# A change to a kernel

A Trainium2 kernel in Tile. Each change is traced through the code before it is run; then its result is given, and at the end why.

## The inputs

From the reference program:

~~~python
D_MODEL = 1024
BATCH = 1
SEQ = 1024
DEPTH = 1
W_BRANCH = D_MODEL
N_BRANCH = 3
POOL_WINDOWS = (2, 4, 8, 16)
N_POOL_GROUPS = len(POOL_WINDOWS)
POOL_GROUP = W_BRANCH // N_POOL_GROUPS
SHORT_CONV = 3
CONFORMER_CONV = 31
LN_EPS = 1e-5
ALPHA = (2 * DEPTH) ** 0.25
BETA = (8 * DEPTH) ** -0.25
SPLIT_SIZES = (
    W_BRANCH, W_BRANCH,
    W_BRANCH, W_BRANCH, W_BRANCH, W_BRANCH,
    W_BRANCH, W_BRANCH, W_BRANCH,
    N_BRANCH * D_MODEL,
)
IN_COLS = int(sum(SPLIT_SIZES))
SPLIT_IDX = [int(v) for v in np.cumsum(SPLIT_SIZES)[:-1]]
kernel_name = "gated_parallel_pool_shortconv_conformer_trunk"
_drawn_inputs = setup_inputs
def setup_inputs(seed: int = 0) -> dict:
    key = jax.random.key(seed)
    ks = jax.random.split(key, 20)
    L, D, W = DEPTH, D_MODEL, W_BRANCH
    n = lambda k, shp, s: jax.random.normal(k, shp, jnp.float32) * s
    return {
        "x": n(ks[0], (BATCH, SEQ, D), 1.0),
        "c": n(ks[1], (BATCH, D), 1.0),
        "w_ada": n(ks[2], (L, D, 3 * D), 0.5 * D ** -0.5),
        "b_ada": n(ks[3], (L, 3 * D), 0.02),
        "w_in": n(ks[4], (L, D, IN_COLS), D ** -0.5),
        "b_in": n(ks[5], (L, IN_COLS), 0.02),
        "pool_w": n(ks[6], (L, N_POOL_GROUPS, POOL_GROUP, POOL_GROUP), POOL_GROUP ** -0.5),
        "pool_scale": 1.0 + n(ks[7], (L, W), 0.1),
        "sc_w": n(ks[8], (L, SHORT_CONV, W), SHORT_CONV ** -0.5),
        "sc_b": n(ks[9], (L, W), 0.02),
        "cf_w": n(ks[10], (L, CONFORMER_CONV, W), CONFORMER_CONV ** -0.5),
        "cf_b": n(ks[11], (L, W), 0.02),
        "cf_ln_g": 1.0 + n(ks[12], (L, W), 0.05),
        "cf_ln_b": n(ks[13], (L, W), 0.02),
        "w_branch": n(ks[14], (L, N_BRANCH, W, D), BETA * W ** -0.5),
        "w_out": n(ks[15], (L, D, D), BETA * D ** -0.5),
        "ln_g": 1.0 + n(ks[16], (L, D), 0.05),
        "ln_b": n(ks[17], (L, D), 0.02),
    }
def setup_inputs(seed=0):
    import zlib
    import numpy as np
    out = dict(_drawn_inputs(seed))
    spreads = {}
    factors = {'b_ada': 8.0,
     'b_in': 8.0,
     'pool_scale': 8.0,
     'sc_b': 64.0,
     'cf_w': 2.97,
     'cf_b': 24.2,
     'cf_ln_g': 44.42,
     'cf_ln_b': 64.0,
     'ln_b': 2.881}
    for name, (base, spread) in spreads.items():
        noise = np.random.default_rng([zlib.crc32(name.encode()), seed]).standard_normal(out[name].shape)
        drawn = base * np.exp(spread * noise) if base else spread * noise
        out[name] = __import__('jax').numpy.asarray(drawn.astype(out[name].dtype))
    for name, factor in factors.items():
        out[name] = (out[name] * factor).astype(out[name].dtype)
    return out
~~~

## The kernel

This version passes the check below.

~~~python
from collections import deque
from contextlib import ExitStack
import concourse.bass as bass
import concourse.tile as tile
from concourse import mybir
from concourse._compat import with_exitstack
from concourse.masks import make_identity
F32 = mybir.dt.float32
F32R = mybir.dt.float32r
AF = mybir.ActivationFunctionType
ALU = mybir.AluOpType
PSUM = bass.MemoryType.PSUM
DRAM = bass.MemoryType.DRAM
P = 128
D = 1024
S = 1024
NT = D // P
HALF = 512
EPS = 1e-5
ALPHA = 2.0 ** 0.25
WINDOWS = (2, 4, 8, 16)
K31 = 31
BIG_SLOTS = 43
RAW_BUFS = 2
SPLIT_BUFS = 5
TAPS = 3
C_AV, C_AG, C_BB, C_BC, C_BH, C_BG, C_CA, C_CB, C_CG, C_M = (i * D for i in range(10))
@with_exitstack
def kernel_body(
    ctx: ExitStack,
    tc: tile.TileContext,
    x, c, w_ada, b_ada, w_in, b_in, pool_w, pool_scale, sc_w, sc_b,
    cf_w, cf_b, cf_ln_g, cf_ln_b, w_branch, w_out, ln_g, ln_b,
    out,
):
    nc = tc.nc
    x, out = x[0], out[0]
    w_ada, w_in, w_branch, w_out = w_ada[0], w_in[0], w_branch[0], w_out[0]
    const = ctx.enter_context(tc.tile_pool(name="const", bufs=1))
    big = ctx.enter_context(tc.tile_pool(name="big", bufs=BIG_SLOTS))
    wraw = ctx.enter_context(tc.tile_pool(name="wraw", bufs=RAW_BUFS))
    wspl = ctx.enter_context(tc.tile_pool(name="wspl", bufs=SPLIT_BUFS))
    small = ctx.enter_context(tc.tile_pool(name="small", bufs=4))
    ps_main = ctx.enter_context(tc.tile_pool(name="ps_main", bufs=3, space=PSUM))
    ps_misc = ctx.enter_context(tc.tile_pool(name="ps_misc", bufs=2, space=PSUM))
    dram = ctx.enter_context(tc.tile_pool(name="dram", bufs=1, space=DRAM))
    def slot(name, dt=F32):
        return big.tile([P, D], dt, tag="big", name=name)
    def main_ps(name):
        return ps_main.tile([P, D], F32, tag="main", name=name)
    def misc_ps(name):
        return ps_misc.tile([P, HALF], F32, tag="misc", name=name)
    def f32(ap):
        return ap.bitcast(F32)
    marks = {}
    def after(late, early):
        tc.add_manual_dep(
            late.ins, early.ins.name,
            mybir.DependencyInfo(mybir.DependencyClass.NoSync, mybir.DependencyReason.DATA),
            reason="slot order",
        )
        return late
    def split(hi, lo, src, mark=None):
        first = nc.scalar.activation(hi, src, AF.Identity)
        if mark is not None:
            after(first, mark)
        nc.vector.tensor_tensor(out=lo, in0=src, in1=f32(hi), op=ALU.subtract)
    def mm3(ps, wh, wl, rh, rl, start, stop):
        nc.tensor.matmul(ps, wl, rh, start=start, stop=False)
        nc.tensor.matmul(ps, wh, rl, start=False, stop=False)
        nc.tensor.matmul(ps, wh, rh, start=False, stop=stop)
    ident = const.tile([P, P], F32, name="ident")
    make_identity(nc, ident)
    ones = const.tile([P, P], F32, name="ones")
    nc.gpsimd.memset(ones, 1.0)
    mean_w = const.tile([P, P], F32, name="mean_w")
    nc.gpsimd.memset(mean_w, 1.0 / D)
    mean_r = const.tile([P, P], F32R, name="mean_r")
    nc.vector.tensor_copy(out=mean_r, in_=mean_w)
    neg_half = const.tile([P, NT], F32, name="neg_half")
    nc.gpsimd.memset(neg_half, -0.5)
    inv_cnt = const.tile([P, 16], F32, name="inv_cnt")
    for t in range(16):
        nc.gpsimd.memset(inv_cnt[:, t : t + 1], 1.0 / (t + 1))
    def rows_of(vec):
        return vec.rearrange("(r p) -> r p", p=P)
    def columns(name, parts, q, cols=None):
        n = sum(a.shape[0] for a in parts)
        rows = slot(f"{name}_rows")[:n, :P]
        at = 0
        for a in parts:
            q.dma_start(out=rows[at : at + a.shape[0], :], in_=a)
            at += a.shape[0]
        if cols is None:
            cols = const.tile([P, n], F32, name=name)
        ps = misc_ps(f"{name}_ps")
        nc.tensor.transpose(ps[:, :n], rows, ident[:n, :n])
        nc.vector.tensor_copy(out=cols, in_=ps[:, :n])
        return cols
    ada_cols = columns("ada_cols", [rows_of(c[0]), rows_of(b_ada[0][: 2 * D])], nc.scalar)
    c_sig = const.tile([P, NT], F32, name="c_sig")
    nc.scalar.activation(c_sig, ada_cols[:, :NT], AF.Sigmoid)
    c_act = const.tile([P, NT], F32, name="c_act")
    nc.vector.tensor_mul(c_act, ada_cols[:, :NT], c_sig)
    u_hi = [slot(f"uh{k}", F32R) for k in range(NT)]
    u_lo = [slot(f"ul{k}", F32R) for k in range(NT)]
    def rstd_of(name, var, n=1):
        r = small.tile([P, n], F32, tag=f"rstd{n}", name=name)
        nc.vector.tensor_scalar_add(r, var, EPS)
        nc.gpsimd.tensor_tensor(out=r, in0=r, in1=neg_half[:, :n], op=ALU.pow)
        return r
    def stats_of(name, t):
        st = small.tile([P, 2, 6], F32, tag="st", name=f"st_{name}")
        for h in range(2):
            nc.vector.bn_stats(out=st[:, h, :], in_=t[:, h * HALF : (h + 1) * HALF])
        mv = small.tile([P, 2], F32, tag="mv", name=f"mv_{name}")
        nc.vector.bn_aggr(out=mv, in_=st.rearrange("p a b -> p (a b)"))
        return mv
    xn = []
    def ln0(i):
        t = slot(f"x{i}")
        nc.sync.dma_start(out=t, in_=x[i * P : (i + 1) * P, :])
        mv = stats_of(f"x{i}", t)
        r = rstd_of(f"r{i}", mv[:, 1:2])
        nmr = small.tile([P, 1], F32, tag="nmr", name=f"nmr{i}")
        nc.vector.tensor_scalar(
            out=nmr, in0=mv[:, 0:1], scalar1=r, scalar2=-1.0, op0=ALU.mult, op1=ALU.mult
        )
        nc.scalar.activation(t, t, AF.Identity, bias=nmr, scale=r)
        xn.append(t)
    def ada_load(k):
        raw = []
        for s in range(2):
            lo = s * D + k * P
            t = slot(f"ada{s}_{k}").rearrange("p (k c) -> p k c", c=P)
            nc.sync.dma_start(out=t, in_=w_ada[:, lo : lo + P].rearrange("(k p) c -> p k c", p=P))
            raw.append(t)
        return raw
    def ada_mod(k, raw):
        ps = misc_ps(f"mod{k}")
        for s in range(2):
            acc = small.tile([P, P], F32, tag="acc", name=f"acc{k}_{s}", bufs=2)
            nc.scalar.activation(acc, raw[s][:, 0, :], AF.Identity, scale=c_act[:, 0:1])
            for kk in range(1, NT):
                nc.vector.scalar_tensor_tensor(
                    out=acc, in0=raw[s][:, kk, :], scalar=c_act[:, kk : kk + 1], in1=acc,
                    op0=ALU.mult, op1=ALU.add,
                )
            nc.tensor.matmul(ps[:, s : s + 1], acc, ones[:, 0:1], start=True, stop=True)
        mod = small.tile([P, 2], F32, tag="mod", name=f"mod{k}", bufs=8)
        b = ada_cols[:, NT:].rearrange("p (s k) -> p s k", s=2)[:, :, k]
        nc.vector.tensor_add(mod, ps[:, :2], b)
        nc.vector.tensor_scalar_add(mod[:, 1:2], mod[:, 1:2], 1.0)
        return mod
    def make_u(k, h, mod):
        ps = misc_ps(f"tr{k}_{h}")
        for i in range(4):
            nc.tensor.transpose(
                ps[:, i * P : (i + 1) * P], xn[4 * h + i][:, k * P : (k + 1) * P], ident
            )
        sl = slice(h * HALF, (h + 1) * HALF)
        t = slot(f"ut{k}_{h}")[:, :HALF]
        nc.scalar.activation(t, ps, AF.Identity, bias=mod[:, 0:1], scale=mod[:, 1:2])
        nc.vector.tensor_copy(out=u_hi[k][:, sl], in_=t)
        nc.vector.tensor_tensor(
            out=u_lo[k][:, sl], in0=t, in1=f32(u_hi[k][:, sl]), op=ALU.subtract
        )
    class Job:
        def __init__(self, name, src, rhs, after, run=None):
            self.name, self.src, self.rhs, self.after = name, src, rhs, after
            self.run_own = run
        def load(self):
            self.raw = wraw.tile([P, D], F32, tag="raw", name=f"raw_{self.name}")
            n = self.src.shape[0] // P
            width = n * self.src.shape[1]
            self.width = width
            nc.sync.dma_start(
                out=self.raw[:, :width].rearrange("p (k c) -> p k c", k=n),
                in_=self.src.rearrange("(k p) c -> p k c", p=P),
            )
        def split(self):
            self.w = []
            for at in range(0, self.width, HALF):
                w = wspl.tile([P, 2, HALF], F32R, tag="w", name=f"w_{self.name}_{at}")
                split(w[:, 0], w[:, 1], self.raw[:, at : at + HALF])
                self.w.append(w)
        def run(self):
            if self.run_own is not None:
                self.run_own(self.w)
                return
            ps = main_ps(f"ps_{self.name}")
            rh, rl = self.rhs()
            for k in range(NT):
                w, ks = self.w[k // 4], slice(k % 4 * P, (k % 4 + 1) * P)
                for h in range(2):
                    sl = slice(h * HALF, (h + 1) * HALF)
                    mm3(
                        ps[:, sl], w[:, 0, ks], w[:, 1, ks],
                        rh[k][:, sl], rl[k][:, sl], k == 0, k == NT - 1,
                    )
            self.after(ps)
    jobs = []
    def proj(col, after):
        jobs.append(
            Job(f"p{col}", w_in[:, col : col + P], lambda: (u_hi, u_lo), after)
        )
    def bias(col):
        return bin_cols[:, col // P : col // P + 1]
    def silu(name, ps, col):
        t = slot(name)
        nc.scalar.activation(t, ps, AF.Sigmoid, bias=bias(col))
        nc.vector.scalar_tensor_tensor(
            out=t, in0=ps, scalar=bias(col), in1=t, op0=ALU.add, op1=ALU.mult
        )
        return t
    def split_slots(name, src, mark=None):
        hi, lo = slot(f"{name}h", F32R), slot(f"{name}l", F32R)
        split(hi, lo, src, mark)
        return hi, lo
    conv_todo = deque()
    conv = {"n": 0, "sum": None}
    h_dram = [dram.tile([P, S], F32, name=f"h_dram{j}") for j in range(NT)]
    def c_pair(j):
        keep = {}
        def after_b(ps):
            col = C_CB + j * P
            keep["s"] = slot(f"cs{j}")
            nc.scalar.activation(keep["s"], ps, AF.Sigmoid, bias=bias(col))
        def after_a(ps):
            col = C_CA + j * P
            g = keep["s"]
            nc.vector.scalar_tensor_tensor(
                out=g, in0=ps, scalar=bias(col), in1=g, op0=ALU.add, op1=ALU.mult
            )
            conv_todo.append([j, g, None, 0])
        proj(C_CB + j * P, after_b)
        proj(C_CA + j * P, after_a)
    def conv_step(n):
        while n > 0 and conv_todo:
            item = conv_todo[0]
            j, g, h, s = item
            w = cfw_cols[:, (K31 - 1 - s) * NT + j : (K31 - 1 - s) * NT + j + 1]
            if s == 0:
                h = item[2] = slot(f"h{j}")
                nc.scalar.activation(h, g, AF.Identity, bias=vec("cf_b", j), scale=w)
            else:
                nc.vector.scalar_tensor_tensor(
                    out=h[:, s:], in0=g[:, : S - s], scalar=w, in1=h[:, s:],
                    op0=ALU.mult, op1=ALU.add,
                )
                n -= 1
            item[3] = s + 1
            if s == K31 - 1:
                conv_todo.popleft()
                if conv["sum"] is None:
                    conv["sum"] = slot("hsum")
                    nc.vector.tensor_copy(out=conv["sum"], in_=h)
                else:
                    nc.vector.tensor_add(conv["sum"], conv["sum"], h)
                nc.gpsimd.dma_start(out=h_dram[j], in_=h)
                conv["n"] += 1
    pooled, pps, y = {}, {}, {}
    def a_v(ct):
        col = C_AV + ct * P
        def after(ps):
            w = WINDOWS[ct // 2]
            v = slot(f"v{ct}")
            nc.scalar.activation(v, ps, AF.Identity, bias=bias(col))
            s, step = v, 1
            while step < w:
                n = slot(f"s{ct}_{step}")
                nc.scalar.copy(n[:, :step], s[:, :step])
                nc.vector.tensor_add(n[:, step:], s[:, step:], s[:, : S - step])
                s, step = n, 2 * step
            head = small.tile([P, 16], F32, tag="head", name=f"head{ct}", bufs=2)
            nc.vector.tensor_mul(head[:, : w - 1], s[:, : w - 1], inv_cnt[:, : w - 1])
            nc.vector.scalar_tensor_tensor(
                out=s, in0=s, scalar=1.0 / w, in1=v, op0=ALU.mult, op1=ALU.subtract
            )
            nc.vector.tensor_sub(s[:, : w - 1], head[:, : w - 1], v[:, : w - 1])
            pooled[ct] = split_slots(f"pool{ct}", s)
        proj(col, after)
    sg_a = {}
    def a_g(ct):
        col = C_AG + ct * P
        def after(ps):
            sg_a[ct] = silu(f"sga{ct}", ps, col)
        proj(col, after)
    def a_pool(g):
        def run(w):
            wv = w[0].rearrange("p s (i o) -> p s i o", i=2)
            for o in range(2):
                ct = 2 * g + o
                ps = main_ps(f"pool_ps{ct}")
                for i in range(2):
                    for h in range(2):
                        sl = slice(h * HALF, (h + 1) * HALF)
                        ph, pl = pooled[2 * g + i]
                        mm3(
                            ps[:, sl], wv[:, 0, i, o * P : (o + 1) * P],
                            wv[:, 1, i, o * P : (o + 1) * P], ph[:, sl], pl[:, sl], i == 0, i == 1,
                        )
                t = sg_a.pop(ct)
                nc.vector.scalar_tensor_tensor(
                    out=t, in0=ps, scalar=vec("pool_scale", ct), in1=t, op0=ALU.mult, op1=ALU.mult
                )
                y[ct] = split_slots(f"ya{ct}", t)
        jobs.append(Job(f"pool{g}", pool_w[0][g], None, None, run=run))
    def b_tile(ct):
        keep = {}
        def after_c(ps):
            keep["c"] = slot(f"bc{ct}")
            nc.scalar.activation(keep["c"], ps, AF.Identity, bias=bias(C_BC + ct * P))
        def after_h(ps):
            g = keep["c"]
            nc.vector.scalar_tensor_tensor(
                out=g, in0=ps, scalar=bias(C_BH + ct * P), in1=g, op0=ALU.add, op1=ALU.mult
            )
            a = keep["a"] = slot(f"ba{ct}")
            nc.scalar.activation(
                a, g, AF.Identity, bias=vec("sc_b", ct), scale=vec("sc_w", 2 * NT + ct)
            )
            for s in (1, 2):
                nc.vector.scalar_tensor_tensor(
                    out=a[:, s:], in0=g[:, : S - s], scalar=vec("sc_w", (2 - s) * NT + ct),
                    in1=a[:, s:], op0=ALU.mult, op1=ALU.add,
                )
        def after_b(ps):
            a = keep["a"]
            nc.vector.scalar_tensor_tensor(
                out=a, in0=ps, scalar=bias(C_BB + ct * P), in1=a, op0=ALU.add, op1=ALU.mult
            )
        def after_g(ps):
            a = keep["a"]
            t = silu(f"bg{ct}", ps, C_BG + ct * P)
            nc.vector.tensor_mul(t, t, a)
            y[ct] = split_slots(f"yb{ct}", t)
        proj(C_BC + ct * P, after_c)
        proj(C_BH + ct * P, after_h)
        proj(C_BB + ct * P, after_b)
        proj(C_BG + ct * P, after_g)
    def c_norm():
        while conv_todo:
            conv_step(K31)
        hs = conv["sum"]
        sh, sl_ = split_slots("hsum", hs, marks["z"])
        ps = main_ps("mean_ps")
        for h in range(2):
            sl = slice(h * HALF, (h + 1) * HALF)
            nc.tensor.matmul(ps[:, sl], mean_r, sl_[:, sl], start=True, stop=False)
            nc.tensor.matmul(ps[:, sl], mean_r, sh[:, sl], start=False, stop=True)
        mean = slot("mean")
        nc.scalar.copy(mean, ps)
        hs = []
        q = None
        for j in range(NT):
            t = slot(f"hc{j}")
            after(nc.sync.dma_start(out=t, in_=h_dram[j]), marks["z"])
            nc.vector.tensor_sub(t, t, mean)
            sq = slot(f"sq{j}")
            nc.scalar.activation(sq, t, AF.Square)
            if q is None:
                q = sq
            else:
                nc.vector.tensor_add(q, q, sq)
            hs.append(t)
        vps = misc_ps("var_ps")
        for i in range(NT):
            nc.tensor.matmul(
                vps[:, i : i + 1], q[:, i * P : (i + 1) * P], mean_w[:, 0:1], start=True, stop=True
            )
        r = rstd_of("c_rstd", vps[:, :NT], NT)
        ps = main_ps("rstd_ps")
        dgs = slot("diag")
        for i in range(NT):
            dg = dgs[:, i * P : (i + 1) * P]
            nc.vector.tensor_scalar_mul(dg, ident, r[:, i : i + 1])
            nc.tensor.matmul(ps[:, i * P : (i + 1) * P], ones, dg, start=True, stop=True)
        rb = slot("rstd_b")
        nc.scalar.copy(rb, ps)
        return hs, rb
    c_state = {}
    def c_g(ct):
        def after(ps):
            if ct == 0:
                c_state["h"], c_state["r"] = c_norm()
            hs, rb = c_state["h"], c_state["r"]
            sg = silu(f"cg{ct}", ps, C_CG + ct * P)
            n = hs[ct]
            nc.vector.tensor_mul(n, n, rb)
            s2 = slot(f"cw{ct}")
            lnb, lng = vec("cf_ln_b", ct), vec("cf_ln_g", ct)
            nc.scalar.activation(s2, n, AF.Sigmoid, bias=lnb, scale=lng)
            nc.scalar.activation(n, n, AF.Identity, bias=lnb, scale=lng)
            nc.vector.tensor_mul(n, n, s2)
            nc.vector.tensor_mul(n, n, sg)
            y[ct] = split_slots(f"yc{ct}", n)
        proj(C_CG + ct * P, after)
    m, m_hi, m_lo = {}, {}, {}
    def merge(b):
        gates = {}
        def gate(d):
            col = C_M + b * D + d * P
            def after(ps):
                gates[d] = slot(f"g{b}_{d}")
                marks["u_done"] = nc.scalar.activation(gates[d], ps, AF.Sigmoid, bias=bias(col))
            proj(col, after)
        def z(d):
            def after(ps):
                g = gates.pop(d)
                nc.vector.tensor_mul(g, ps, g)
                if b == 0:
                    m[d] = g
                    return
                marks["z"] = nc.vector.tensor_add(m[d], m[d], g)
            jobs.append(
                Job(
                    f"z{b}_{d}", w_branch[b][:, d * P : (d + 1) * P],
                    lambda: ([y[k][0] for k in range(NT)], [y[k][1] for k in range(NT)]), after,
                )
            )
        gate(0)
        gate(1)
        for d in range(NT):
            z(d)
            if d + 2 < NT:
                gate(d + 2)
    N_BRANCH = 3
    c_pair(0)
    for g in range(4):
        a_v(2 * g)
        a_v(2 * g + 1)
        a_g(2 * g)
        a_g(2 * g + 1)
        a_pool(g)
        if g % 2 == 1:
            c_pair((g + 1) // 2)
    n0 = len(jobs)
    merge(0)
    tail = jobs[n0:]
    del jobs[n0:]
    for i, job in enumerate(tail):
        jobs.append(job)
        if i == 7:
            c_pair(3)
    c_pair(4)
    for ct in range(NT):
        b_tile(ct)
        if ct in (2, 5, 7):
            c_pair({2: 5, 5: 6, 7: 7}[ct])
    merge(1)
    for ct in range(NT):
        c_g(ct)
    n_c = len(jobs)
    merge(2)
    jobs[0].load()
    mods = {}
    raws = {}
    for i in range(4):
        ln0(i)
    for k in range(NT):
        raws[k] = ada_load(k)
        if k < 4:
            ln0(4 + k)
        if k == 1:
            jobs[0].split()
            jobs[1].load()
        if k == 3:
            jobs[1].split()
            jobs[2].load()
        mods[k] = ada_mod(k, raws[k])
        make_u(k, 0, mods[k])
        if k >= 3:
            for kk in [k - 3] if k < NT - 1 else range(k - 3, NT):
                make_u(kk, 1, mods[kk])
    sh, sc = rows_of, None
    bin_cols = columns("bin_cols", [rows_of(b_in[0])], nc.gpsimd)
    names = [
        ("pool_scale", rows_of(pool_scale[0])),
        ("sc_w", sc_w[0].rearrange("j (r p) -> (j r) p", p=P)),
        ("sc_b", rows_of(sc_b[0])),
        ("cf_b", rows_of(cf_b[0])),
        ("cf_ln_g", rows_of(cf_ln_g[0])),
        ("cf_ln_b", rows_of(cf_ln_b[0])),
    ]
    vec_cols = columns("vec_cols", [a for _, a in names], nc.gpsimd)
    base, at = {}, 0
    for n, a in names:
        base[n] = at
        at += a.shape[0]
    def vec(n, i):
        return vec_cols[:, base[n] + i : base[n] + i + 1]
    cfw = cf_w[0].rearrange("j (r p) -> (j r) p", p=P)
    nr = K31 * NT // 2
    cfw_cols = const.tile([P, 2 * nr], F32, name="cfw_cols")
    for i in range(2):
        sl = slice(i * nr, (i + 1) * nr)
        columns(f"cfw{i}", [cfw[sl, :]], nc.gpsimd, cfw_cols[:, sl])
    final = {}
    gate_dram = dram.tile([1, D], F32, name="gate_dram")
    def gate_row(kk):
        raw = wraw.tile([P, D], F32, tag="raw", name=f"rawg{kk}")
        nc.sync.dma_start(out=raw, in_=w_ada[kk * P : (kk + 1) * P, 2 * D :])
        if kk == 0:
            final["acc"] = slot("gacc")
            nc.scalar.activation(final["acc"], raw, AF.Identity, scale=c_act[:, 0:1])
            return
        acc = final["acc"]
        nc.vector.scalar_tensor_tensor(
            out=acc, in0=raw, scalar=c_act[:, kk : kk + 1], in1=acc, op0=ALU.mult, op1=ALU.add
        )
        if kk == NT - 1:
            row = slot("gate_row")[0:1, :]
            nc.gpsimd.dma_start(out=row, in_=b_ada[0:1, 2 * D :])
            for h in range(2):
                sl = slice(h * HALF, (h + 1) * HALF)
                ps = misc_ps(f"gate_ps{h}")
                nc.tensor.matmul(ps[0:1, :], ones[:, 0:1], acc[:, sl], start=True, stop=True)
                nc.vector.tensor_add(row[:, sl], row[:, sl], ps[0:1, :])
            nc.gpsimd.dma_start(out=gate_dram, in_=row)
    wo = {}
    def gate_load():
        final["gate"] = slot("gate_b")
        after(nc.sync.dma_start(out=final["gate"], in_=gate_dram[0].partition_broadcast(P)), marks["u_done"])
    def wout_prep(k):
        raw = wraw.tile([P, D], F32, tag="raw", name=f"rawo{k}")
        after(nc.sync.dma_start(out=raw, in_=w_out[k * P : (k + 1) * P, :]), marks["u_done"])
        nc.vector.tensor_mul(raw, raw, final["gate"])
        wo[k] = split_slots(f"wo{k}", raw)
    for i in range(2):
        if not hasattr(jobs[i], "raw"):
            jobs[i].load()
        if not hasattr(jobs[i], "w"):
            jobs[i].split()
    n_jobs = len(jobs)
    for i, job in enumerate(jobs):
        if i + 2 < n_jobs and not hasattr(jobs[i + 2], "raw"):
            jobs[i + 2].load()
        if i + 1 < n_jobs and not hasattr(jobs[i + 1], "w"):
            jobs[i + 1].split()
        job.run()
        conv_step(TAPS)
        if 6 <= i < 6 + NT:
            gate_row(i - 6)
        if i == n_jobs - 3:
            gate_load()
            for d in range(NT - 2):
                m_hi[d], m_lo[d] = split_slots(f"m{d}", m[d])
        if i >= n_jobs - 2:
            d = i - n_jobs + NT
            m_hi[d], m_lo[d] = split_slots(f"m{d}", m[d])
        if i >= n_jobs - 3:
            for k in ((0, 1), (2, 3, 4), (5, 6, 7))[i - n_jobs + 3]:
                wout_prep(k)
    g_b, b_b = slot("ln_g_b"), slot("ln_b_b")
    after(nc.gpsimd.dma_start(out=g_b, in_=ln_g[0].partition_broadcast(P)), marks["z"])
    after(nc.gpsimd.dma_start(out=b_b, in_=ln_b[0].partition_broadcast(P)), marks["z"])
    for i in range(NT):
        ts_ = slice(i * P, (i + 1) * P)
        xt = slot(f"xr{i}")
        after(nc.sync.dma_start(out=xt, in_=x[ts_, :]), marks["z"])
        ps = main_ps(f"out_ps{i}")
        st = small.tile([P, 2, 6], F32, tag="st", name=f"st_o{i}")
        for h in range(2):
            sl = slice(h * HALF, (h + 1) * HALF)
            for k in range(NT):
                mm3(
                    ps[:, sl], m_hi[k][:, ts_], m_lo[k][:, ts_],
                    wo[k][0][:, sl], wo[k][1][:, sl], k == 0, k == NT - 1,
                )
            nc.vector.scalar_tensor_tensor(
                out=xt[:, sl], in0=xt[:, sl], scalar=ALPHA, in1=ps[:, sl], op0=ALU.mult, op1=ALU.add
            )
            nc.vector.bn_stats(out=st[:, h, :], in_=xt[:, sl])
        mv = small.tile([P, 2], F32, tag="mv", name=f"mv_o{i}")
        nc.vector.bn_aggr(out=mv, in_=st.rearrange("p a b -> p (a b)"))
        r = rstd_of(f"ro{i}", mv[:, 1:2])
        for h in range(2):
            sl = slice(h * HALF, (h + 1) * HALF)
            nc.vector.scalar_tensor_tensor(
                out=xt[:, sl], in0=xt[:, sl], scalar=mv[:, 0:1], in1=g_b[:, sl],
                op0=ALU.subtract, op1=ALU.mult,
            )
            nc.vector.scalar_tensor_tensor(
                out=xt[:, sl], in0=xt[:, sl], scalar=r, in1=b_b[:, sl], op0=ALU.mult, op1=ALU.add
            )
            nc.sync.dma_start(out=out[ts_, sl], in_=xt[:, sl])
_INS = [
    "x", "c", "w_ada", "b_ada", "w_in", "b_in", "pool_w", "pool_scale", "sc_w", "sc_b",
    "cf_w", "cf_b", "cf_ln_g", "cf_ln_b", "w_branch", "w_out", "ln_g", "ln_b",
]
_OUTS = [((1, S, D), "float32")]
def kernel(**inputs):
    import numpy as _np
    import concourse.bacc as _bacc
    import concourse.tile as _tile
    from concourse import mybir as _mybir
    from concourse.bass_utils import run_bass_kernel_spmd as _run
    nc = _bacc.Bacc("TRN2", target_bir_lowering=False, num_devices=1)
    arrays, args = {}, []
    for name in _INS:
        a = _np.ascontiguousarray(inputs[name])
        arrays[f"in_{name}_dram"] = a
        args.append(nc.dram_tensor(f"in_{name}_dram", a.shape, _mybir.dt.from_np(a.dtype), kind="ExternalInput").ap())
    for i, (shape, dtype) in enumerate(_OUTS):
        dt = _mybir.dt.from_np(_np.dtype(dtype))
        args.append(nc.dram_tensor(f"out_{i}_dram", shape, dt, kind="ExternalOutput").ap())
    with _tile.TileContext(nc) as tc:
        kernel_body(tc, *args)
    r = _run(nc, [arrays], core_ids=[0])
    return r.results[0]["out_0_dram"]
~~~

## The check

Each version is built for the chip and then run in the instruction-level simulator with its race detector on. The run must end, and the outputs must be finite and agree with the reference within bounds. A version can fail by a data race, a semaphore race, a deadlock, NaN or inf, wrong values, a read of memory that it has not written, or a refusal by the build. The simulator fills memory that was never written with NaN and refuses most reads of bytes that still belong to an earlier tile. Tile gives a tile its slot at its first write; tiles of one tag take their slots in the order in which the code first writes them, while other ready work may be reordered; a deadlock over slots is found when the kernel is built.

## Change 1, to the kernel above

~~~diff
--- before.py
+++ after.py
@@ -20,10 +20,15 @@
 ALPHA = 2.0 ** 0.25
 WINDOWS = (2, 4, 8, 16)
 K31 = 31
+def HI_ACT(k, h):
+    return True
 BIG_SLOTS = 43
 RAW_BUFS = 2
 SPLIT_BUFS = 5
-TAPS = 3
+TAPS = 4
+PAIR_EVERY = 6
+C_STAGE = 4
+C_YS = (0, 1, 1, 2, 3, 3, 4, 5)
 C_AV, C_AG, C_BB, C_BC, C_BH, C_BG, C_CA, C_CB, C_CG, C_M = (i * D for i in range(10))
 @with_exitstack
 def kernel_body(
@@ -60,10 +65,8 @@
             reason="slot order",
         )
         return late
-    def split(hi, lo, src, mark=None):
-        first = nc.scalar.activation(hi, src, AF.Identity)
-        if mark is not None:
-            after(first, mark)
+    def split(hi, lo, src):
+        nc.scalar.activation(hi, src, AF.Identity)
         nc.vector.tensor_tensor(out=lo, in0=src, in1=f32(hi), op=ALU.subtract)
     def mm3(ps, wh, wl, rh, rl, start, stop):
         nc.tensor.matmul(ps, wl, rh, start=start, stop=False)
@@ -102,6 +105,8 @@
     nc.scalar.activation(c_sig, ada_cols[:, :NT], AF.Sigmoid)
     c_act = const.tile([P, NT], F32, name="c_act")
     nc.vector.tensor_mul(c_act, ada_cols[:, :NT], c_sig)
+    ada_b = ada_cols[:, NT:]
+    nc.vector.tensor_scalar_add(ada_b[:, NT:], ada_b[:, NT:], 1.0)
     u_hi = [slot(f"uh{k}", F32R) for k in range(NT)]
     u_lo = [slot(f"ul{k}", F32R) for k in range(NT)]
     def rstd_of(name, var, n=1):
@@ -128,30 +133,33 @@
         )
         nc.scalar.activation(t, t, AF.Identity, bias=nmr, scale=r)
         xn.append(t)
+    ada_src = w_ada.rearrange("(k p) (s d) -> p s k d", p=P, s=3)
     def ada_load(k):
         raw = []
-        for s in range(2):
-            lo = s * D + k * P
-            t = slot(f"ada{s}_{k}").rearrange("p (k c) -> p k c", c=P)
-            nc.sync.dma_start(out=t, in_=w_ada[:, lo : lo + P].rearrange("(k p) c -> p k c", p=P))
-            raw.append(t)
+        for q in range(2):
+            t = slot(f"ada{q}_{k}").rearrange("p (s k c) -> p s k c", s=2, c=P)
+            for s in range(2):
+                nc.sync.dma_start(
+                    out=t[:, s], in_=ada_src[:, s, 4 * q : 4 * q + 4, k * P : (k + 1) * P]
+                )
+            raw += [t[:, :, i, :] for i in range(4)]
         return raw
     def ada_mod(k, raw):
         ps = misc_ps(f"mod{k}")
+        acc = small.tile([P, 2, P], F32, tag="acc", name=f"acc{k}", bufs=2)
+        nc.scalar.activation(acc, raw[0], AF.Identity, scale=c_act[:, 0:1])
+        for kk in range(1, NT):
+            nc.vector.scalar_tensor_tensor(
+                out=acc, in0=raw[kk], scalar=c_act[:, kk : kk + 1], in1=acc,
+                op0=ALU.mult, op1=ALU.add,
+            )
         for s in range(2):
-            acc = small.tile([P, P], F32, tag="acc", name=f"acc{k}_{s}", bufs=2)
-            nc.scalar.activation(acc, raw[s][:, 0, :], AF.Identity, scale=c_act[:, 0:1])
-            for kk in range(1, NT):
-                nc.vector.scalar_tensor_tensor(
-                    out=acc, in0=raw[s][:, kk, :], scalar=c_act[:, kk : kk + 1], in1=acc,
-                    op0=ALU.mult, op1=ALU.add,
-                )
-            nc.tensor.matmul(ps[:, s : s + 1], acc, ones[:, 0:1], start=True, stop=True)
+            nc.tensor.matmul(ps[:, s : s + 1], acc[:, s], ones[:, 0:1], start=True, stop=True)
         mod = small.tile([P, 2], F32, tag="mod", name=f"mod{k}", bufs=8)
-        b = ada_cols[:, NT:].rearrange("p (s k) -> p s k", s=2)[:, :, k]
+        b = ada_b.rearrange("p (s k) -> p s k", s=2)[:, :, k]
         nc.vector.tensor_add(mod, ps[:, :2], b)
-        nc.vector.tensor_scalar_add(mod[:, 1:2], mod[:, 1:2], 1.0)
         return mod
+    ut = {}
     def make_u(k, h, mod):
         ps = misc_ps(f"tr{k}_{h}")
         for i in range(4):
@@ -159,9 +167,14 @@
                 ps[:, i * P : (i + 1) * P], xn[4 * h + i][:, k * P : (k + 1) * P], ident
             )
         sl = slice(h * HALF, (h + 1) * HALF)
-        t = slot(f"ut{k}_{h}")[:, :HALF]
+        if h == 0:
+            ut[k] = slot(f"ut{k}")
+        t = ut[k][:, sl]
         nc.scalar.activation(t, ps, AF.Identity, bias=mod[:, 0:1], scale=mod[:, 1:2])
-        nc.vector.tensor_copy(out=u_hi[k][:, sl], in_=t)
+        if HI_ACT(k, h):
+            nc.scalar.activation(u_hi[k][:, sl], t, AF.Identity)
+        else:
+            nc.vector.tensor_copy(out=u_hi[k][:, sl], in_=t)
         nc.vector.tensor_tensor(
             out=u_lo[k][:, sl], in0=t, in1=f32(u_hi[k][:, sl]), op=ALU.subtract
         )
@@ -169,8 +182,12 @@
         def __init__(self, name, src, rhs, after, run=None):
             self.name, self.src, self.rhs, self.after = name, src, rhs, after
             self.run_own = run
-        def load(self):
-            self.raw = wraw.tile([P, D], F32, tag="raw", name=f"raw_{self.name}")
+        def load(self, first=False):
+            self.first = first
+            if first:
+                self.raw = slot(f"raw_{self.name}")
+            else:
+                self.raw = wraw.tile([P, D], F32, tag="raw", name=f"raw_{self.name}")
             n = self.src.shape[0] // P
             width = n * self.src.shape[1]
             self.width = width
@@ -181,24 +198,31 @@
         def split(self):
             self.w = []
             for at in range(0, self.width, HALF):
-                w = wspl.tile([P, 2, HALF], F32R, tag="w", name=f"w_{self.name}_{at}")
+                name = f"w_{self.name}_{at}"
+                if self.first:
+                    w = slot(name, F32R).rearrange("p (s c) -> p s c", s=2)
+                else:
+                    w = wspl.tile([P, 2, HALF], F32R, tag="w", name=name)
                 split(w[:, 0], w[:, 1], self.raw[:, at : at + HALF])
                 self.w.append(w)
+        def part(self, k, h):
+            if not hasattr(self, "ps"):
+                self.ps = main_ps(f"ps_{self.name}")
+            rh, rl = self.rhs()
+            w, ks = self.w[k // 4], slice(k % 4 * P, (k % 4 + 1) * P)
+            sl = slice(h * HALF, (h + 1) * HALF)
+            mm3(
+                self.ps[:, sl], w[:, 0, ks], w[:, 1, ks], rh[k][:, sl], rl[k][:, sl], k == 0, k == NT - 1,
+            )
         def run(self):
             if self.run_own is not None:
-                self.run_own(self.w)
+                self.run_own(self.w[0])
                 return
-            ps = main_ps(f"ps_{self.name}")
-            rh, rl = self.rhs()
-            for k in range(NT):
-                w, ks = self.w[k // 4], slice(k % 4 * P, (k % 4 + 1) * P)
-                for h in range(2):
-                    sl = slice(h * HALF, (h + 1) * HALF)
-                    mm3(
-                        ps[:, sl], w[:, 0, ks], w[:, 1, ks],
-                        rh[k][:, sl], rl[k][:, sl], k == 0, k == NT - 1,
-                    )
-            self.after(ps)
+            if not hasattr(self, "ps"):
+                for k in range(NT):
+                    for h in range(2):
+                        self.part(k, h)
+            self.after(self.ps)
     jobs = []
     def proj(col, after):
         jobs.append(
@@ -213,9 +237,9 @@
             out=t, in0=ps, scalar=bias(col), in1=t, op0=ALU.add, op1=ALU.mult
         )
         return t
-    def split_slots(name, src, mark=None):
+    def split_slots(name, src):
         hi, lo = slot(f"{name}h", F32R), slot(f"{name}l", F32R)
-        split(hi, lo, src, mark)
+        split(hi, lo, src)
         return hi, lo
     conv_todo = deque()
     conv = {"n": 0, "sum": None}
@@ -259,6 +283,8 @@
                     nc.vector.tensor_add(conv["sum"], conv["sum"], h)
                 nc.gpsimd.dma_start(out=h_dram[j], in_=h)
                 conv["n"] += 1
+                if conv["n"] == NT:
+                    c_mean()
     pooled, pps, y = {}, {}, {}
     def a_v(ct):
         col = C_AV + ct * P
@@ -288,7 +314,6 @@
         proj(col, after)
     def a_pool(g):
         def run(w):
-            wv = w[0].rearrange("p s (i o) -> p s i o", i=2)
             for o in range(2):
                 ct = 2 * g + o
                 ps = main_ps(f"pool_ps{ct}")
@@ -296,9 +321,9 @@
                     for h in range(2):
                         sl = slice(h * HALF, (h + 1) * HALF)
                         ph, pl = pooled[2 * g + i]
+                        ws = slice((2 * i + o) * P, (2 * i + o + 1) * P)
                         mm3(
-                            ps[:, sl], wv[:, 0, i, o * P : (o + 1) * P],
-                            wv[:, 1, i, o * P : (o + 1) * P], ph[:, sl], pl[:, sl], i == 0, i == 1,
+                            ps[:, sl], w[:, 0, ws], w[:, 1, ws], ph[:, sl], pl[:, sl], i == 0, i == 1,
                         )
                 t = sg_a.pop(ct)
                 nc.vector.scalar_tensor_tensor(
@@ -339,65 +364,62 @@
         proj(C_BH + ct * P, after_h)
         proj(C_BB + ct * P, after_b)
         proj(C_BG + ct * P, after_g)
-    def c_norm():
-        while conv_todo:
-            conv_step(K31)
-        hs = conv["sum"]
-        sh, sl_ = split_slots("hsum", hs, marks["z"])
+    c_state = {}
+    def c_mean():
+        sh, sl_ = split_slots("hsum", conv["sum"])
         ps = main_ps("mean_ps")
         for h in range(2):
             sl = slice(h * HALF, (h + 1) * HALF)
             nc.tensor.matmul(ps[:, sl], mean_r, sl_[:, sl], start=True, stop=False)
             nc.tensor.matmul(ps[:, sl], mean_r, sh[:, sl], start=False, stop=True)
-        mean = slot("mean")
-        nc.scalar.copy(mean, ps)
-        hs = []
-        q = None
-        for j in range(NT):
-            t = slot(f"hc{j}")
-            after(nc.sync.dma_start(out=t, in_=h_dram[j]), marks["z"])
-            nc.vector.tensor_sub(t, t, mean)
-            sq = slot(f"sq{j}")
-            nc.scalar.activation(sq, t, AF.Square)
-            if q is None:
-                q = sq
-            else:
-                nc.vector.tensor_add(q, q, sq)
-            hs.append(t)
+        c_state["mean"] = slot("mean")
+        nc.scalar.copy(c_state["mean"], ps)
+    def c_load(j):
+        t = slot(f"hc{j}")
+        after(nc.sync.dma_start(out=t, in_=h_dram[j]), marks["z"])
+        c_state[j] = t
+    def c_square(j):
+        t = c_state[j]
+        nc.vector.tensor_sub(t, t, c_state["mean"])
+        sq = slot(f"sq{j}")
+        nc.scalar.activation(sq, t, AF.Square)
+        if j == 0:
+            c_state["q"] = sq
+        else:
+            nc.vector.tensor_add(c_state["q"], c_state["q"], sq)
+    def c_rstd():
+        q = c_state["q"]
         vps = misc_ps("var_ps")
         for i in range(NT):
             nc.tensor.matmul(
                 vps[:, i : i + 1], q[:, i * P : (i + 1) * P], mean_w[:, 0:1], start=True, stop=True
             )
-        r = rstd_of("c_rstd", vps[:, :NT], NT)
+        c_state["rstd"] = rstd_of("c_rstd", vps[:, :NT], NT)
+    def c_spread():
         ps = main_ps("rstd_ps")
-        dgs = slot("diag")
         for i in range(NT):
-            dg = dgs[:, i * P : (i + 1) * P]
-            nc.vector.tensor_scalar_mul(dg, ident, r[:, i : i + 1])
+            dg = small.tile([P, 2, P], F32, tag="acc", name=f"diag{i}", bufs=2)[:, 0]
+            nc.vector.tensor_scalar_mul(dg, ident, c_state["rstd"][:, i : i + 1])
             nc.tensor.matmul(ps[:, i * P : (i + 1) * P], ones, dg, start=True, stop=True)
-        rb = slot("rstd_b")
-        nc.scalar.copy(rb, ps)
-        return hs, rb
-    c_state = {}
+        c_state["rb"] = slot("rstd_b")
+        nc.scalar.copy(c_state["rb"], ps)
+    def c_scale(ct):
+        nc.vector.tensor_mul(c_state[ct], c_state[ct], c_state["rb"])
+    def c_y(ct):
+        n, sg = c_state[ct], c_state["sg", ct]
+        lnb, lng = vec("cf_ln_b", ct), vec("cf_ln_g", ct)
+        s2 = slot(f"cw{ct}")
+        nc.scalar.activation(s2, n, AF.Sigmoid, bias=lnb, scale=lng)
+        nc.scalar.activation(n, n, AF.Identity, bias=lnb, scale=lng)
+        nc.vector.tensor_mul(n, n, s2)
+        nc.vector.tensor_mul(n, n, sg)
+        y[ct] = split_slots(f"yc{ct}", n)
     def c_g(ct):
         def after(ps):
-            if ct == 0:
-                c_state["h"], c_state["r"] = c_norm()
-            hs, rb = c_state["h"], c_state["r"]
-            sg = silu(f"cg{ct}", ps, C_CG + ct * P)
-            n = hs[ct]
-            nc.vector.tensor_mul(n, n, rb)
-            s2 = slot(f"cw{ct}")
-            lnb, lng = vec("cf_ln_b", ct), vec("cf_ln_g", ct)
-            nc.scalar.activation(s2, n, AF.Sigmoid, bias=lnb, scale=lng)
-            nc.scalar.activation(n, n, AF.Identity, bias=lnb, scale=lng)
-            nc.vector.tensor_mul(n, n, s2)
-            nc.vector.tensor_mul(n, n, sg)
-            y[ct] = split_slots(f"yc{ct}", n)
+            c_state["sg", ct] = silu(f"cg{ct}", ps, C_CG + ct * P)
         proj(C_CG + ct * P, after)
     m, m_hi, m_lo = {}, {}, {}
-    def merge(b):
+    def merge(b, AHEAD=2):
         gates = {}
         def gate(d):
             col = C_M + b * D + d * P
@@ -419,61 +441,78 @@
                     lambda: ([y[k][0] for k in range(NT)], [y[k][1] for k in range(NT)]), after,
                 )
             )
-        gate(0)
-        gate(1)
+        for d in range(AHEAD):
+            gate(d)
         for d in range(NT):
             z(d)
-            if d + 2 < NT:
-                gate(d + 2)
-    N_BRANCH = 3
+            if d + AHEAD < NT:
+                gate(d + AHEAD)
+    hooks = {}
+    def hook(i, f, *args):
+        hooks.setdefault(i, []).append((f, args))
     c_pair(0)
+    n_first = len(jobs)
     for g in range(4):
         a_v(2 * g)
         a_v(2 * g + 1)
         a_g(2 * g)
         a_g(2 * g + 1)
         a_pool(g)
-        if g % 2 == 1:
-            c_pair((g + 1) // 2)
-    n0 = len(jobs)
     merge(0)
-    tail = jobs[n0:]
-    del jobs[n0:]
-    for i, job in enumerate(tail):
-        jobs.append(job)
-        if i == 7:
-            c_pair(3)
-    c_pair(4)
     for ct in range(NT):
         b_tile(ct)
-        if ct in (2, 5, 7):
-            c_pair({2: 5, 5: 6, 7: 7}[ct])
+    rest = jobs[n_first:]
+    del jobs[n_first:]
+    j = 1
+    for i, job in enumerate(rest):
+        jobs.append(job)
+        if i % PAIR_EVERY == PAIR_EVERY - 1 and j < NT:
+            c_pair(j)
+            j += 1
+    assert j == NT
+    n_b = len(jobs)
     merge(1)
+    n_c = len(jobs)
     for ct in range(NT):
         c_g(ct)
-    n_c = len(jobs)
     merge(2)
-    jobs[0].load()
-    mods = {}
-    raws = {}
+    for j in range(NT):
+        hook(n_c, c_load, j)
+        hook(n_c + j // 2, c_square, j)
+    hook(n_c + C_STAGE, c_rstd)
+    hook(n_c + C_STAGE + 1, c_spread)
+    for at, ct in zip(C_YS, range(NT)):
+        hook(n_c + C_STAGE + 1 + ct // 3, c_scale, ct)
+        hook(n_c + C_STAGE + 1 + at, c_y, ct)
+    N_FIRST = 3
+    mods, raws, done = {}, {}, set()
+    def first_part(n, k):
+        if (n, k) not in done:
+            done.add((n, k))
+            for h in range(2):
+                jobs[n].part(k, h)
     for i in range(4):
         ln0(i)
+    raws[0] = ada_load(0)
+    for k in range(N_FIRST):
+        jobs[k].load(first=True)
+        if k < 2:
+            ln0(4 + 2 * k)
+            ln0(5 + 2 * k)
+        raws[k + 1] = ada_load(k + 1)
     for k in range(NT):
-        raws[k] = ada_load(k)
-        if k < 4:
-            ln0(4 + k)
-        if k == 1:
-            jobs[0].split()
-            jobs[1].load()
-        if k == 3:
-            jobs[1].split()
-            jobs[2].load()
+        if k + 1 < NT and k + 1 not in raws:
+            raws[k + 1] = ada_load(k + 1)
         mods[k] = ada_mod(k, raws[k])
-        make_u(k, 0, mods[k])
-        if k >= 3:
-            for kk in [k - 3] if k < NT - 1 else range(k - 3, NT):
-                make_u(kk, 1, mods[kk])
-    sh, sc = rows_of, None
+        for h in range(2):
+            make_u(k, h, mods[k])
+        if k < N_FIRST:
+            jobs[k].split()
+        for kk in range(k):
+            for n in range(min(k, N_FIRST)):
+                first_part(n, kk)
+    for n in range(N_FIRST):
+        first_part(n, NT - 1)
     bin_cols = columns("bin_cols", [rows_of(b_in[0])], nc.gpsimd)
     names = [
         ("pool_scale", rows_of(pool_scale[0])),
@@ -525,8 +564,8 @@
     def wout_prep(k):
         raw = wraw.tile([P, D], F32, tag="raw", name=f"rawo{k}")
         after(nc.sync.dma_start(out=raw, in_=w_out[k * P : (k + 1) * P, :]), marks["u_done"])
-        nc.vector.tensor_mul(raw, raw, final["gate"])
-        wo[k] = split_slots(f"wo{k}", raw)
+        wo[k] = slot(f"wo{k}h", F32R), slot(f"wo{k}l", F32R)
+        split(*wo[k], raw)
     for i in range(2):
         if not hasattr(jobs[i], "raw"):
             jobs[i].load()
@@ -540,6 +579,8 @@
             jobs[i + 1].split()
         job.run()
         conv_step(TAPS)
+        for f, args in hooks.get(i, ()):
+            f(*args)
         if 6 <= i < 6 + NT:
             gate_row(i - 6)
         if i == n_jobs - 3:
@@ -568,8 +609,10 @@
                     ps[:, sl], m_hi[k][:, ts_], m_lo[k][:, ts_],
                     wo[k][0][:, sl], wo[k][1][:, sl], k == 0, k == NT - 1,
                 )
-            nc.vector.scalar_tensor_tensor(
-                out=xt[:, sl], in0=xt[:, sl], scalar=ALPHA, in1=ps[:, sl], op0=ALU.mult, op1=ALU.add
+            t = slot(f"og{i}_{h}")[:, :HALF]
+            nc.vector.tensor_mul(t, ps[:, sl], final["gate"][:, sl])
+            nc.vector.scalar_tensor_tensor(
+                out=xt[:, sl], in0=xt[:, sl], scalar=ALPHA, in1=t, op0=ALU.mult, op1=ALU.add
             )
             nc.vector.bn_stats(out=st[:, h, :], in_=xt[:, sl])
         mv = small.tile([P, 2], F32, tag="mv", name=f"mv_o{i}")
~~~

### Trace

1. The hunks, in order.
 - Constants: HI_ACT, TAPS 4, PAIR_EVERY 6, C_STAGE 4, C_YS.
 - `split` and `split_slots` lose their mark.
 - `ada_b`: 1.0 is added to the scale half in place.
 - `ada_load`/`ada_mod`: two slots of [P,2,4,128]; "acc" becomes [P,2,P].
 - `make_u`: one `ut` slot per k; u_hi written by ScalarE.
 - `Job`: the first three jobs use "big" for raw and w; `part` allows early matmuls into "main" PSUM.
 - `a_pool`: flat weight index.
 - `c_norm` and part of `c_g`'s `after` become `c_mean`, `c_load`, `c_square`, `c_rstd`, `c_spread`, `c_scale`, `c_y`, all but `c_mean` driven by `hooks`; diag moves to tag "acc".
 - Job order: pairs spread over the list, merge(1) before the c_g jobs.
 - Prologue: N_FIRST = 3.
 - `wout_prep` drops the gate; the output stage multiplies by it in new slots `og`.

2. Adaln: does the new indexing name the same data? `t[:, s]` is [P,4,128], the source `ada_src[:, s, 4q:4q+4, ...]` is [P,4,128], and raw[4q+i] = `t[:, :, i, :]` is row block 4q+i for both s. `ada_b` columns 8..15 get the +1 that `mod[:, 1:2]` used to get. The values agree.

3. Prologue order: job 0, 1 and 2 are C_CB, C_CA and a_v(0), all ordinary jobs. At k=1 the parts of job 0 for kk=0 run, after `jobs[0].split()` at k=0; at k=7 kk=0..6 are closed, and `first_part(n, NT - 1)` gives the stop. x4..x7 are normalised before make_u(0,1). Three "main" tiles of two banks each fill the pool's six banks, each accumulation in its own bank. Job 3's tile waits for job 0's `after`, which needs only misc tiles and slots. No cycle there.

4. Pool weights: raw holds 2 row blocks of 256 columns, so block i, output o starts at (2i+o)*128, as `ws` says. Gate: scaling w_out's columns equals scaling the product's columns by `final["gate"][:, sl]`. Both are equivalent.

5. SBUF bytes per partition: big 43*4096 = 176128, wraw 8192, wspl 5*4096 = 20480: 204800. Const: four 512s, then 32+64+96+32+32+384+256+992: 3936. Small, rounded up to 32 B: rstd1 128, rstd8 128, st 256, mv 128, nmr 128, acc 2048, mod 256, head 128: 3200. Sum 211936, against about 208 KiB = 212992 by the Trainium skill's SBUF page. It fits on the printed tiles; any scratch inside make_identity is not printed.

6. Job numbers. `rest` has 20 + 16 + 32 = 68 jobs; seven pairs follow i = 5, 11, ..., 41. So n_b = 2+68+14 = 84, n_c = 100, c_g is 100..107, and merge(2) starts at 108: gate0 108, gate1 109, z0 110, gate2 111. Pair j sits at jobs 8j and 8j+1. A convolution takes 30 counted taps, with 4 per job, so it ends within 8 jobs; the eighth begins at 57 and `c_mean` runs near 64, long before 100.

7. Slots up to job 99. At the last gate of merge(0): u 16, y 16, eight gates/m, conv g, h, sum 3: 43, which just fits; pair 6 comes after z7. In merge(1): u 16, m 8, y 16, mean 1, two gates: 43, again exact, each next gate waiting on a z already written earlier in the code.

8. Are all y of branch C in place before z0 of merge(2)? The last entry of C_YS gives c_y(7) at 100+4+1+5 = 110. In the loop `job.run()` comes before `for f, args in hooks.get(i, ())`. Job 110 is z0, and its lambda reads `y[7]` during the run, so it gets the pair made by b_tile(7). c_y(6) at 109 is in time. Thus z2_0 would multiply by branch B's block 7: a wrong product for m[0].

9. What does that late read do to slots? A tile is released only after all its accessors, so yb7's hi and lo stay held until job 110. Counting from job 100: u 16, m 8, yb7 2 are fixed, 26 slots.
 - Jobs 100..103: at 103, mean 1, hc 8, q 1, sq 1, sg 4: 41.
 - Job 105: hc 8, sg0..5 6, rb 1: 41; cw0 takes 42, then yc0's pair replaces hc0 and sg0.
 - Job 106: sg6 makes 42; cw1 and cw2 peak at 43.
 - Job 107: sg7 makes 43 (26 + y0..2 6 + hc3..7 5 + sg3..7 5 + rb 1). cw3 needs a 44th. It can be served: c_scale(6) and c_scale(7) need no slot, may be reordered ahead, and free rb. After c_y(3): 26 + 8 + 4 + 4 = 42.

10. Job 108: gate0's tile `g2_0` is first written there, 43. The hooks at 108 then hold c_y(4), whose `s2 = slot(f"cw{ct}")` needs the 44th. Who could free one? u waits for later gates of merge(2), which need slots behind cw4 in tag order. m waits for the splits near the end. yc0..3 and yb7 wait for z jobs; z0 reads y[4], y[5], y[6], made only after cw4. g2_0 waits for z0. hc4..7 and sg4..7 are freed by their c_y, the first of which is stuck on cw4. Nothing ready releases a slot.

11. Could cw4 overtake g2_0? Tiles of one tag are first written in code order, and job 108's activation precedes its hooks, so no. Without yb7 the count at cw4 would be 42, so the late read alone causes the excess.

12. The remaining stages. `og` slots come after the gates and u are gone, with m_hi/m_lo 16, wo 16, gate, g_b, b_b and xt; there is room. The diag tiles in "acc" rotate over two buffers, each read by its matmul. The mark on `c_load` is set, since merge(1) is over. No other fault appears.

13. Weighing: the stale y[7] is certain and would yield wrong values if the run finished. The same read pins two slots, and the 43-slot tag then closes a cycle at cw4 on every schedule, found at build before any value exists. The forecast is a deadlock over slots, with wrong values as the alternative if the slot count is off.

Verdict before the run: it deadlocks (chance of passing: 3 in 100).

### Result

The version deadlocked.

~~~text
DeadlockException: Deadlock detected!
Tile cw4_7578 (needed by I-7579, InstActivation from kernel.py::412) is waiting for a slot of tag 'big' of pool 'big' (bufs=43); all of that tag's slots are held by cg4_7253, cg5_7325, cg6_7424, cg7_7505, g0_0_2499, g0_1_2562, g0_2_2687, g0_3_2939, g0_4_3064, g0_5_3189, g0_6_3441, g0_7_3566, g2_0_7576, hc4_6984, hc5_6986, hc6_6988, hc7_6990, uh0_120, uh1_121, uh2_122, uh3_123, uh4_124, uh5_125, uh6_126, uh7_127, ul0_128, ul1_129, ul2_130, ul3_131, ul4_132, ul5_133, ul6_134, ul7_135, yb7h_5961, yb7l_5962, yc0h_7361, yc0l_7362, yc1h_7432, yc1l_7433, yc2h_7441, yc2l_7442, yc3h_7513, yc3l_7514.
Tile ps_z2_1_7799 (needed by I-7800, InstMatmult from kernel.py::72) is waiting for a slot of tag 'main' of pool 'ps_main' (bufs=3); all of that tag's slots are held by ps_p11392_7604, ps_p11520_7740, ps_z2_0_7672.
Tile w_z2_2_0_7852 (needed by I-7853, InstActivation from kernel.py::69) is waiting for a slot of tag 'w' of pool 'wspl' (bufs=5); all of that tag's slots are held by w_p11648_0_7793, w_p11648_512_7796, w_z2_0_512_7601, w_z2_1_0_7734, w_z2_1_512_7737.
Tile raw_z2_3_7909 (needed by I-7910, InstDMACopy from kernel.py::194) is waiting for a slot of tag 'raw' of pool 'wraw' (bufs=2); all of that tag's slots are held by raw_p11776_7850, raw_z2_2_7791.
If the tiles on a line above must be live at the same time, raise bufs= for their tag or give some of them another tag.
  line 651, in kernel: with _tile.TileContext(nc) as tc:
~~~

## Trying a fix

Steps 8 to 10 found this: the final 5 in `C_YS` puts c_y(7) at job 110, after z0 reads `y[7]`. So `yb7h_5961` and `yb7l_5962` stay among the 43 holders and `cw4_7578` starves. c_y(7) must run by job 109's hooks.

~~~diff
--- before.py
+++ after.py
@@ -29,5 +29,5 @@
 PAIR_EVERY = 6
 C_STAGE = 4
-C_YS = (0, 1, 1, 2, 3, 3, 4, 5)
+C_YS = (0, 1, 1, 2, 3, 3, 4, 4)
 C_AV, C_AG, C_BB, C_BC, C_BH, C_BG, C_CA, C_CB, C_CG, C_M = (i * D for i in range(10))
 @with_exitstack
~~~

z0 now reads branch C's block 7, and yb7 is released after job 99. With u and m at 24 slots, cw4 needs the 42nd. At job 109, y0..5 12, hc 2, sg 2 and two gates make 42, and cw6 takes 43; cw7 also peaks at 43. Wout_prep(4) at job 122 reaches 43 too. Both fit exactly. The risk is a miscount there, or a race or value fault that the build hid. Chance of passing: 84 in 100.

The patched version passed the check.

The run passed, so z0 takes branch C's block 7 and the build finds a slot for every tile. It gives no peak, so the counts of 43 rest on the code; the patched version was not run on a chip. The patch cures the fault and keeps the whole change, giving up only the one-job later place of `c_y(7)`. The lambda's `y[k]`, keyed by block alone, could still hide such a late write.

## Why change 1 failed

Tile's rule decides: tiles of one tag are first written in code order, so `cw4` cannot let a later `c_y` or z job free slots first. The late read itself comes from the loop, where `job.run()` precedes the hooks, while `y[k]` is looked up as the job runs. Before the change, `c_g`'s `after` made each `y[ct]` inside its own job, ahead of all of `merge(2)`.

On a chip. The build stops while the instructions are being ordered, so no program exists and nothing reaches a chip.

The trace in hindsight. The trace's forecast was right. Step 8 decided it, with steps 9 and 10 giving the count and step 11 the order within the tag.

The result bears out step 9 on job 107: `yc3h` and `yc3l` are held and `rstd_b` is not, so `cw3` did get a slot. Step 5 left make_identity's scratch open as unprinted; the build reports no lack of space.

The wrong product named in steps 8 and 13 has the same cause. In the patched version `c_y(7)` runs at 109 and `z(0)` reads at 110, and the outputs agree with the reference.

To carry over. When per-tile work is moved from a job's own callback into hooks that run after numbered jobs, compare the last hook's number with the first job that reads its result. If one dictionary key serves successive branches, count the older tiles that a late read keeps in the tag's slots.
